# A change to a kernel

A Trainium2 kernel in Tile. Each change is traced through the code before it is run; then its result is given, and at the end why.

## The inputs

From the reference program:

~~~python
D_MODEL = 1024
BATCH = 1
SEQ = 512
DEPTH = 2
DEC_BATCH = 1
DEC_SEQ = 32
PAST_LEN = 128
CHUNK = 64
N_MIXERS = 2
N_CONV = (DEPTH + 1) // 2
N_ATTN = DEPTH // 2
N_HEADS = 8
HEAD_DIM = 64
V_DIM = 2 * HEAD_DIM
D_FF = 2816
CONV_WIDTH = 31
CONV_STATE = CONV_WIDTH - 1
Q_BLOCK = 128
EPS = 1e-6
FFN_RES = 0.5
kernel_name = "streaming_conformer_diffattn_hybrid"
_first_inputs = setup_inputs
~~~

The reference program's inputs, by name, type and shape:

~~~text
x_prompt: float32 [1, 512, 1024]
x_sample: float32 [1, 32, 1024]
cache_k: float32 [1, 1, 128, 16, 64]
cache_v: float32 [1, 1, 128, 8, 128]
state_conv: float32 [1, 1, 30, 1024]
ffn1_norm: float32 [2, 1024]
ffn1_w_gate: float32 [2, 1024, 2816]
ffn1_w_up: float32 [2, 1024, 2816]
ffn1_w_down: float32 [2, 2816, 1024]
mix_norm: float32 [2, 1024]
ffn2_norm: float32 [2, 1024]
ffn2_w_gate: float32 [2, 1024, 2816]
ffn2_w_up: float32 [2, 1024, 2816]
ffn2_w_down: float32 [2, 2816, 1024]
conv_w_pw1: float32 [1, 1024, 2048]
conv_b_pw1: float32 [1, 2048]
conv_w_dw: float32 [1, 31, 1024]
conv_b_dw: float32 [1, 1024]
conv_ln_g: float32 [1, 1024]
conv_ln_b: float32 [1, 1024]
conv_w_pw2: float32 [1, 1024, 1024]
conv_b_pw2: float32 [1, 1024]
attn_w_qkv: float32 [1, 1024, 3072]
attn_lambda_q1: float32 [1, 64]
attn_lambda_k1: float32 [1, 64]
attn_lambda_q2: float32 [1, 64]
attn_lambda_k2: float32 [1, 64]
attn_subln: float32 [1, 128]
attn_w_o: float32 [1, 1024, 1024]
final_norm: float32 [1024]
~~~

## The kernel

This version passes the check below.

~~~python
import math
from contextlib import ExitStack
import concourse.bass as bass
import concourse.tile as tile
from concourse import mybir
from concourse._compat import with_exitstack
from concourse.masks import make_identity
F32 = mybir.dt.float32
F32R = mybir.dt.float32r
AF = mybir.ActivationFunctionType
ALU = mybir.AluOpType
AX = mybir.AxisListType
P = 128
NPR = 512
NSM = 32
T = NPR + NSM
HT = T // 2
DM = 1024
KD = DM // P
DFF = 2816
KF = DFF // P
NH = 8
PAST = 128
CW = 31
ST = CW - 1
UE = ST + NPR + ST + NSM
EPS = 1e-6
LI = 0.8 - 0.6 * math.exp(-0.3)
BIG = -float(2.0 ** 100)
DCH = (8, 7, 7)
V_F1 = 0
V_MIX = 16
V_F2 = 32
V_FIN = 48
V_BPW1 = 56
V_BDW = 72
V_LNG = 80
V_LNB = 88
V_BPW2 = 96
V_SUB = 104
V_LAM = 105
V_DW = 109
V_BDX = V_DW + KD * CW
V_N = V_BDX + 4 * KD
SCHED = {
    False: dict(s=((3, 6, 10), (7, 10, 14), (12, 16, 20), (18, 22, 27)), vt=13, pv=31, sm=(5, 8, 12, 17),
                n=((22, 24), (34, 36)), f=(0, 0, 0), w=(4, 4, 4)),
    True: dict(s=((3, 5, 8), (6, 9, 12), (10, 13, 16), (14, 17, 20)), vt=10, pv=22, sm=(5, 7, 9, 13),
               n=((16, 18), (23, 24)), f=(0, 0, 0), w=(4, 4, 4)),
}
D_T = (0, 1, 2, 3)
P_T = (4, 5, 6, 7)
NU = (NPR + 2 * 32) // 4
NX = NU + 8
NJ = 9
@with_exitstack
def trunk_kernel(ctx, tc, xT, ckT, cv, stT, stP, wtp, vec, gu0, dn0, pw1, pw2, gu1, dn1,
                 gu2, dn2, qkv, wo, gu3, dn3, yT, kT, vT, cpT, csT):
    nc = tc.nc
    const = ctx.enter_context(tc.tile_pool(name="const", bufs=1))
    xp = ctx.enter_context(tc.tile_pool(name="xp", bufs=1))
    wraw = ctx.enter_context(tc.tile_pool(name="wraw", bufs=3))
    wsp = ctx.enter_context(tc.tile_pool(name="wsp", bufs=3))
    tp = ctx.enter_context(tc.tile_pool(name="tp", bufs=2))
    def f32(t):
        return t.bitcast(F32)
    def halves(t):
        return t.rearrange("p (a n) -> p a n", a=2)
    vecs = const.tile([P, V_N], F32, name="vecs")
    ident = const.tile([P, P], F32, name="ident")
    ones_d = const.tile([P, P], F32, name="ones_d")
    ones_e = const.tile([P, P], F32, name="ones_e")
    one_1 = const.tile([64, P], F32, name="one_1")
    eps_t = const.tile([P, 1], F32, name="eps_t")
    ones_m = const.tile([P, P], F32, name="ones_m")
    sel = const.tile([P, 64], F32, name="sel")
    neglam = const.tile([P, 1], F32, name="neglam")
    lamcol = const.tile([P, 1], F32, name="lamcol")
    subc = const.tile([P, 1], F32, name="subc")
    lprod = const.tile([64, 2], F32, name="lprod")
    lexp = const.tile([P, 2], F32, name="lexp")
    x = [xp.tile([P, T], F32, name=f"x{k}") for k in range(KD)]
    def vcol(c):
        return vecs[:, c:c + 1]
    chunks = []
    def add_rows(ap):
        for m in range(ap.shape[0]):
            chunks.append((ap[m], ap.shape[2]))
    def add_down(ap):
        for o in range(KD):
            c = 0
            for n in DCH:
                chunks.append((ap[o, :, c * P:(c + n) * P], n * P))
                c += n
    for g, d, mid in ((gu0, dn0, (pw1, pw2)), (gu1, dn1, ()), (gu2, dn2, (qkv, wo)), (gu3, dn3, ())):
        add_rows(g)
        add_down(d)
        for w in mid:
            add_rows(w)
    WMAX = 1024
    RAWB, LOOK = 3, 2
    raw_t, spl_t = {}, {}
    pos = {"load": 0, "split": 0, "get": 0}
    def w_load():
        i = pos["load"]
        if i >= len(chunks):
            return
        ap, n = chunks[i]
        t = wraw.tile([P, WMAX], F32, tag="wr", name="wr")
        nc.sync.dma_start(out=t[:, :n], in_=ap)
        raw_t[i] = t
        pos["load"] += 1
    def w_split():
        i = pos["split"]
        if i >= len(chunks):
            return
        n = chunks[i][1]
        r = raw_t.pop(i)
        hi = wsp.tile([P, WMAX], F32R, tag="whi", name="whi")
        lo = wsp.tile([P, WMAX], F32R, tag="wlo", name="wlo")
        nc.scalar.activation(out=hi[:, :n], in_=r[:, :n], func=AF.Copy)
        nc.vector.tensor_tensor(out=lo[:, :n], in0=r[:, :n], in1=f32(hi[:, :n]), op=ALU.subtract)
        spl_t[i] = (hi, lo)
        pos["split"] += 1
        w_load()
    def w_ahead(i):
        while pos["split"] <= min(i, len(chunks) - 1):
            w_split()
    def w_get(look=LOOK):
        i = pos["get"]
        pos["get"] += 1
        w_ahead(i + look)
        return spl_t.pop(i)
    def mm3(ps, w, c, xh, xl, first, last):
        hi, lo = w
        a = c * P
        wh, wl = hi[:, a:a + P], lo[:, a:a + P]
        for s in range(2):
            nc.tensor.matmul(out=ps[:, s, :HT], lhsT=wh, rhs=xh[:, s * HT:(s + 1) * HT],
                             start=first, stop=False)
        for s in range(2):
            nc.tensor.matmul(out=ps[:, s, :HT], lhsT=wh, rhs=xl[:, s * HT:(s + 1) * HT],
                             start=False, stop=False)
        for s in range(2):
            nc.tensor.matmul(out=ps[:, s, :HT], lhsT=wl, rhs=xh[:, s * HT:(s + 1) * HT],
                             start=False, stop=last)
    def pv(ps):
        return ps[:, :, :HT]
    xh, xl = {}, {}
    nst = {}
    def norm_tile(k, gc, split=True, sq=True):
        if split:
            h = xp.tile([P, T], F32R, tag=f"xh{k}", name=f"xh{k}")
            l = xp.tile([P, T], F32R, tag=f"xl{k}", name=f"xl{k}")
            nc.scalar.activation(out=h, in_=x[k], func=AF.Copy, scale=vcol(gc + k))
            nc.vector.scalar_tensor_tensor(out=l, in0=x[k], scalar=vcol(gc + k), in1=f32(h),
                                           op0=ALU.mult, op1=ALU.subtract)
            xh[k], xl[k] = h, l
        if sq:
            norm_sq(k)
    def norm_sq(k):
        if k == 0:
            nst["acc"] = tp.tile([P, T], F32, tag="acc", name="acc", bufs=1)
            nc.scalar.activation(out=nst["acc"], in_=x[k], func=AF.Square)
        else:
            sq = tp.tile([P, T], F32, tag="sq", name="sq", bufs=1)
            nc.scalar.activation(out=sq, in_=x[k], func=AF.Square)
            nc.vector.tensor_tensor(out=nst["acc"], in0=nst["acc"], in1=sq, op=ALU.add)
    def bcast_sum(ps, lhs, src, n=T):
        if n == T:
            for s in range(2):
                nc.tensor.matmul(out=ps[:, s, :HT], lhsT=lhs, rhs=src[:, s * HT:(s + 1) * HT],
                                 start=True, stop=True)
        else:
            nc.tensor.matmul(out=ps, lhsT=lhs, rhs=src, start=True, stop=True)
    def norm_fin(ps, table=AF.Silu):
        bcast_sum(ps, ones_d, nst["acc"])
        r = tp.tile([P, T], F32, tag="r", name="r", bufs=1)
        nc.scalar.activation(out=halves(r), in_=pv(ps), func=AF.Sqrt, bias=eps_t)
        if table is not None:
            nc.scalar.preload_act_table(table)
        nc.vector.reciprocal(out=r, in_=r)
        nst["r"] = r
    def split(src, h, l):
        nc.scalar.activation(out=h, in_=src, func=AF.Copy)
        nc.vector.tensor_tensor(out=l, in0=src, in1=f32(h), op=ALU.subtract)
    def proj(ps, w, last=None):
        for k in range(KD):
            mm3(ps, w, k, xh[k], xl[k], k == 0, k == KD - 1)
    def ffn(alloc, done, first=False):
        with tc.tile_pool(name="hp", bufs=1) as hp:
            hh, hl = [], []
            for m in range(KF):
                pg = alloc()
                w = w_get()
                if m == 0 and first:
                    for k in range(KD):
                        norm_sq(k)
                proj(pg, w)
                if m == 0 and not first:
                    norm_fin(alloc())
                pu = alloc()
                w = w_get()
                proj(pu, w)
                if m == 0 and first:
                    norm_fin(alloc())
                r = halves(nst["r"])
                g = tp.tile([P, T], F32, tag="g", name="g")
                u = tp.tile([P, T], F32, tag="u", name="u")
                nc.vector.tensor_tensor(out=halves(g), in0=pv(pg), in1=r, op=ALU.mult)
                nc.scalar.activation(out=g, in_=g, func=AF.Silu)
                nc.vector.tensor_tensor(out=halves(u), in0=pv(pu), in1=r, op=ALU.mult)
                nc.vector.tensor_tensor(out=g, in0=g, in1=u, op=ALU.mult)
                h = hp.tile([P, T], F32R, name=f"hh{m}")
                l = hp.tile([P, T], F32R, name=f"hl{m}")
                split(g, h, l)
                hh.append(h)
                hl.append(l)
            for o in range(KD):
                ps = alloc()
                k = 0
                for n in DCH:
                    w = w_get()
                    for c in range(n):
                        mm3(ps, w, c, hh[k], hl[k], k == 0, k == KF - 1)
                        k += 1
                nc.vector.scalar_tensor_tensor(out=halves(x[o]), in0=pv(ps), scalar=0.5, in1=halves(x[o]),
                                               op0=ALU.mult, op1=ALU.add)
                done(o)
    def conv(alloc, next_gc):
        with tc.tile_pool(name="cp", bufs=1) as cp, \
             tc.tile_pool(name="dp", bufs=1, space=bass.MemoryType.DRAM) as dp:
            conv_body(alloc, next_gc, cp, dp)
    def conv_body(alloc, next_gc, cp, dp):
        NO = UE - ST
        taps = []
        u_t, c_t, x_t = {}, {}, {}
        wt = {}
        wtn = [0]
        def ct(tag, shape, dt=F32, bufs=1):
            return cp.tile(shape, dt, tag=tag, name=tag, bufs=bufs)
        def wt_load():
            i = wtn[0]
            if i < 4 * len(P_T):
                t = ct("wt", [P, NJ * P], bufs=4)
                nc.sync.dma_start(out=t, in_=wtp[i])
                wt[i] = t
                wtn[0] += 1
        def pop(n):
            for _ in range(min(n, len(taps))):
                taps.pop(0)()
        def queue_taps(j):
            e = u_t[j]
            acc = []
            def tap(t):
                if t == 0:
                    acc.extend((ct(f"c{j}", [P, NO]), ct(f"d{j}", [P, NO])))
                    c_t[j] = acc[0]
                a = acc[t % 2]
                wcol = vcol(V_DW + j * CW + t)
                if t == 0:
                    nc.scalar.activation(out=a, in_=e[:, t:t + NO], func=AF.Identity, scale=wcol, bias=vcol(V_BDW + j))
                elif t == 1:
                    nc.scalar.activation(out=a, in_=e[:, t:t + NO], func=AF.Copy, scale=wcol)
                else:
                    nc.vector.scalar_tensor_tensor(out=a, in0=e[:, t:t + NO], scalar=wcol, in1=a,
                                                   op0=ALU.mult, op1=ALU.add)
            tap(0)
            tap(1)
            for t in range(2, CW):
                taps.append(lambda t=t: tap(t))
            taps.append(lambda: nc.vector.tensor_tensor(out=acc[0], in0=acc[0], in1=acc[1], op=ALU.add))
        def segs(j, dst):
            c = c_t[j]
            if j in D_T:
                return [(dst[:, 0:NPR], c[:, 0:NPR]), (dst[:, NPR:T], c[:, NPR + ST:NO])]
            out = []
            for d0, d1, n0, n1 in ((0, NPR, 0, 128), (NPR, T, 136, 144)):
                out.append((dst[:, d0:d1].rearrange("q (n p) -> q n p", p=4),
                            c[:, :, n0:n1].rearrange("q p n -> q n p")))
            return out
        def pw1_pair(j, first):
            pg = alloc()
            proj(pg, w_get())
            if first:
                norm_fin(alloc(), AF.Sigmoid)
            r = halves(nst["r"])
            a = tp.tile([P, T], F32, tag="u", name="a")
            g = tp.tile([P, T], F32, tag="g", name="g")
            nc.vector.tensor_tensor(out=halves(g), in0=pv(pg), in1=r, op=ALU.mult)
            nc.scalar.activation(out=g, in_=g, func=AF.Sigmoid, bias=vcol(V_BPW1 + KD + j))
            pop(5)
            pa = alloc()
            proj(pa, w_get())
            nc.vector.tensor_tensor(out=halves(a), in0=pv(pa), in1=r, op=ALU.mult)
            if j in D_T:
                e = ct(f"u{j}", [P, UE])
                nc.gpsimd.memset(e[:, 0:ST], 0.0)
                nc.gpsimd.dma_start(out=e[:, ST + NPR:2 * ST + NPR], in_=stT[:, j, :])
                for d0, s0, n in ((ST, 0, NPR), (2 * ST + NPR, NPR, NSM)):
                    nc.vector.scalar_tensor_tensor(out=e[:, d0:d0 + n], in0=a[:, s0:s0 + n],
                                                   scalar=vcol(V_BPW1 + j), in1=g[:, s0:s0 + n],
                                                   op0=ALU.add, op1=ALU.mult)
                nc.gpsimd.dma_start(out=cpT[:, j, :], in_=e[:, NPR:NPR + ST])
                nc.gpsimd.dma_start(out=csT[:, j, :], in_=e[:, UE - ST:UE])
                u_t[j] = e
                queue_taps(j)
            else:
                e = ct(f"u{j}", [P, 4, NU])
                nc.gpsimd.dma_start(out=e[:, :, 128:136], in_=stP[:, j])
                for d0, s0, n in ((0, 0, 128), (136, NPR, 8)):
                    nc.vector.scalar_tensor_tensor(out=e[:, :, d0:d0 + n].rearrange("q s n -> q n s"),
                                                   in0=a[:, s0:s0 + 4 * n].rearrange("q (n s) -> q n s", s=4),
                                                   scalar=vcol(V_BPW1 + j),
                                                   in1=g[:, s0:s0 + 4 * n].rearrange("q (n s) -> q n s", s=4),
                                                   op0=ALU.add, op1=ALU.mult)
                d = dp.tile([4, 4, 32, NU], F32, tag="du", name="du", bufs=2)
                for q in range(4):
                    nc.sync.dma_start(out=d[q].rearrange("s c n -> c s n"), in_=e[32 * q:32 * q + 32])
                xt = ct("X", [P, 4, NX], bufs=3)
                nc.gpsimd.memset(xt[:, :, 0:8], 0.0)
                nc.sync.dma_start(out=xt[:, :, 8:NX], in_=d.rearrange("g s c n -> (s c) g n"))
                x_t[j] = xt
                cs = ct("cs", [P, 64], bufs=2)
                for z, n0 in ((0, 120), (32, 136)):
                    nc.gpsimd.tensor_copy(out=cs[:, z:z + 32].rearrange("q (n s) -> q n s", s=4),
                                          in_=e[:, :, n0:n0 + 8].rearrange("q s n -> q n s"))
                nc.gpsimd.dma_start(out=cpT[:, j, :], in_=cs[:, 2:32])
                nc.gpsimd.dma_start(out=csT[:, j, :], in_=cs[:, 34:64])
            pop(5)
        def pconv(j):
            ps = alloc()
            xt = x_t.pop(j)
            cv_sb = ct("cvP", [P, 4, NU], bufs=2)
            b = 4 * P_T.index(j)
            for q in range(4):
                o = ps[:, q % 2, (q // 2) * 256:(q // 2) * 256 + NU]
                w = wt.pop(b + q)
                for t in range(NJ):
                    nc.tensor.matmul(out=o, lhsT=w[:, t * P:(t + 1) * P], rhs=xt[:, q, t:t + NU],
                                     start=t == 0, stop=t == NJ - 1)
                wt_load()
            for q in range(4):
                o = ps[:, q % 2, (q // 2) * 256:(q // 2) * 256 + NU]
                nc.scalar.activation(out=cv_sb[:, q, :], in_=o, func=AF.Identity, bias=vcol(V_BDX + 4 * j + q))
            d = dp.tile([4, 4, 32, NU], F32, tag="dc", name="dc", bufs=2)
            nc.sync.dma_start(out=d.rearrange("g p c n -> (p c) g n"), in_=cv_sb)
            c = ct(f"c{j}", [P, 4, NU])
            for q in range(4):
                nc.sync.dma_start(out=c[32 * q:32 * q + 32], in_=d[q].rearrange("p c n -> c p n"))
            c_t[j] = c
        dtl = {}
        mu = ct("mu", [P, T])
        sde = ct("sde", [P, T])
        sqe = ct("sqe", [P, T])
        def center(j, eng):
            t = ct(f"d{j}", [P, T])
            for (o, i_), (m, _) in zip(segs(j, t), segs(j, mu)):
                eng.tensor_tensor(out=o, in0=i_, in1=m, op=ALU.subtract)
            dtl[j] = t
        def square(j, accum):
            t = dtl[j]
            q = ct("sqc", [P, T], bufs=2)
            nc.scalar.activation(out=q, in_=t, func=AF.Square)
            if accum == 0:
                nc.gpsimd.tensor_copy(out=sde, in_=t)
                nc.gpsimd.tensor_copy(out=sqe, in_=q)
            elif accum == 1:
                nc.gpsimd.tensor_tensor(out=sde, in0=sde, in1=t, op=ALU.add)
                nc.gpsimd.tensor_tensor(out=sqe, in0=sqe, in1=q, op=ALU.add)
            return q
        def acc_mm(ps, src, first, last):
            for s in range(2):
                nc.tensor.matmul(out=ps[:, s, :HT], lhsT=ones_d, rhs=src[:, s * HT:(s + 1) * HT],
                                 start=first, stop=last)
        for _ in range(4):
            wt_load()
        csum = ct("csum", [P, T])
        for j in range(KD):
            pw1_pair(j, j == 0)
            if j == P_T[2]:
                pconv(P_T[0])
                pop(10)
        while len(taps) > 2 * (CW - 1):
            pop(1)
        for n, j in enumerate(D_T[:2]):
            for o, i_ in segs(j, csum):
                if n == 0:
                    nc.gpsimd.tensor_copy(out=o, in_=i_)
                else:
                    nc.gpsimd.tensor_tensor(out=o, in0=o, in1=i_, op=ALU.add)
        pconv(P_T[1])
        pop(12)
        pm = alloc()
        for s in range(2):
            nc.tensor.matmul(out=pm[:, s, :HT], lhsT=ones_m, rhs=csum[:, s * HT:(s + 1) * HT], start=True, stop=True)
        nc.scalar.activation(out=halves(mu), in_=pv(pm), func=AF.Copy)
        center(D_T[0], nc.gpsimd)
        center(D_T[1], nc.gpsimd)
        center(P_T[0], nc.gpsimd)
        while len(taps) > CW - 1:
            pop(1)
        pconv(P_T[2])
        square(D_T[0], 0)
        square(D_T[1], 1)
        center(D_T[2], nc.gpsimd)
        center(P_T[1], nc.gpsimd)
        pop(12)
        pconv(P_T[3])
        square(P_T[0], 1)
        square(D_T[2], 1)
        square(P_T[1], 1)
        pop(len(taps))
        late = (P_T[2], D_T[3], P_T[3])
        pd = alloc()
        pq = alloc()
        for n, j in enumerate(late):
            center(j, nc.vector)
            q = square(j, 2)
            if n == 1:
                acc_mm(pd, sde, False, False)
                acc_mm(pq, sqe, False, False)
            acc_mm(pd, dtl[j], n == 0, n == len(late) - 1)
            acc_mm(pq, q, n == 0, n == len(late) - 1)
        d2 = ct("csum", [P, T])
        rs = ct("mu", [P, T])
        nb = ct("sde", [P, T])
        nc.scalar.activation(out=halves(d2), in_=pv(pd), func=AF.Square)
        nc.scalar.preload_act_table(AF.Sqrt)
        nc.vector.tensor_tensor(out=halves(rs), in0=pv(pq), in1=halves(d2), op=ALU.subtract)
        nc.scalar.activation(out=rs, in_=rs, func=AF.Sqrt, bias=eps_t)
        nc.scalar.preload_act_table(AF.Silu)
        nc.vector.reciprocal(out=rs, in_=rs)
        nc.vector.scalar_tensor_tensor(out=halves(nb), in0=pv(pd), scalar=-1.0, in1=halves(rs),
                                       op0=ALU.mult, op1=ALU.mult)
        yh, yl = [], []
        def y_lo(j):
            l = ct(f"c{j}", [P, T], F32R)
            nc.vector.tensor_tensor(out=l, in0=dtl[j], in1=f32(yh[j]), op=ALU.subtract)
            yl.append(l)
        for j in range(KD):
            t = dtl[j]
            nc.vector.tensor_tensor(out=t, in0=t, in1=rs, op=ALU.mult)
            nc.vector.tensor_tensor(out=t, in0=t, in1=nb, op=ALU.add)
            if j:
                y_lo(j - 1)
            nc.scalar.activation(out=t, in_=t, func=AF.Silu, scale=vcol(V_LNG + j), bias=vcol(V_LNB + j))
            h = ct(f"u{j}", [P, T], F32R)
            nc.scalar.activation(out=h, in_=t, func=AF.Copy)
            yh.append(h)
        y_lo(KD - 1)
        pss = [alloc() for _ in range(4)]
        for k in range(KD):
            if k % 2 == 0:
                w = w_get()
            for q in range(4):
                mm3(pss[q], w, (k % 2) * 4 + q, yh[k], yl[k], k == 0, k == KD - 1)
        def fin(o, ps):
            nc.vector.scalar_tensor_tensor(out=halves(x[o]), in0=pv(ps), scalar=vcol(V_BPW2 + o),
                                           in1=halves(x[o]), op0=ALU.add, op1=ALU.add)
        for o in range(4):
            fin(o, pss[o])
        for o in range(4):
            norm_tile(o, next_gc)
        for o in range(4, KD):
            ps = alloc()
            w = w_get()
            for k in range(KD):
                mm3(ps, w, k, yh[k], yl[k], k == 0, k == KD - 1)
            fin(o, ps)
            norm_tile(o, next_gc)
    def attn(mm, at, done):
        with tc.tile_pool(name="ap", bufs=1) as ap:
            attn_body(mm, at, done, ap)
    def attn_body(mm, at, done, ap):
        sc = 0.125
        st = {}
        oh, ol = {}, {}
        def A(tag, shape, dt=F32, bufs=1):
            return ap.tile(shape, dt, tag=tag, name=tag, bufs=bufs)
        pl = at()
        nc.vector.tensor_tensor(out=lprod[:, 0:1], in0=vecs[0:64, V_LAM:V_LAM + 1],
                                in1=vecs[0:64, V_LAM + 1:V_LAM + 2], op=ALU.mult)
        nc.vector.tensor_tensor(out=lprod[:, 1:2], in0=vecs[0:64, V_LAM + 2:V_LAM + 3],
                                in1=vecs[0:64, V_LAM + 3:V_LAM + 4], op=ALU.mult)
        nc.tensor.matmul(out=pl[:, 0:2], lhsT=one_1, rhs=lprod, start=True, stop=True)
        nc.scalar.activation(out=lexp, in_=pl[:, 0:2], func=AF.Exp)
        nc.vector.scalar_tensor_tensor(out=neglam, in0=lexp[:, 1:2], scalar=-LI, in1=lexp[:, 0:1],
                                       op0=ALU.add, op1=ALU.subtract)
        nc.vector.memset(lamcol, 1.0)
        for p0 in (32, 96):
            nc.vector.tensor_copy(out=lamcol[p0:p0 + 32, :], in_=neglam[p0:p0 + 32, :])
        nc.vector.tensor_scalar(out=subc, in0=vcol(V_SUB), scalar1=1.0 - LI, scalar2=None, op0=ALU.mult)
        ck = A("ck", [P, NH * PAST])
        cvt = A("cv", [P, NH * P])
        nc.gpsimd.dma_start(out=ck, in_=ckT)
        nc.gpsimd.dma_start(out=cvt, in_=cv)
        def fin_q(h):
            ps = st.pop(("m", h, 0))
            qf = tp.tile([P, T], F32, tag="g", name="qf")
            nc.vector.tensor_tensor(out=halves(qf), in0=pv(ps), in1=halves(nst["r"]), op=ALU.mult)
            qh, ql = A("qh", [P, NPR], F32R, 2), A("ql", [P, NPR], F32R, 2)
            split(qf[:, :NPR], qh, ql)
            qz = A("qz", [P, 64], F32, 2)
            nc.gpsimd.memset(qz, 0.0)
            nc.gpsimd.tensor_copy(out=qz[0:64, 0:32], in_=qf[0:64, NPR:T])
            nc.gpsimd.tensor_copy(out=qz[64:128, 32:64], in_=qf[64:128, NPR:T])
            st[h] = {"qh": qh, "ql": ql, "qz": qz}
        def fin_k(h):
            ps = st.pop(("m", h, 1))
            kf = tp.tile([P, T], F32, tag="u", name="kf")
            nc.vector.tensor_tensor(out=halves(kf), in0=pv(ps), in1=halves(nst["r"]), op=ALU.mult)
            nc.gpsimd.dma_start(out=kT[:, h, :], in_=kf)
            kh, kl = A("kh", [P, NPR], F32R, 2), A("kl", [P, NPR], F32R, 2)
            split(kf[:, :NPR], kh, kl)
            ks = A("ks", [P, NSM], F32, 2)
            nc.gpsimd.tensor_copy(out=ks, in_=kf[:, NPR:T])
            st[h].update(ks=ks, kh=kh, kl=kl)
        def fin_v(h):
            ps = st.pop(("m", h, 2))
            vf = tp.tile([P, T], F32, tag="g", name="vf")
            nc.vector.tensor_tensor(out=halves(vf), in0=pv(ps), in1=halves(nst["r"]), op=ALU.mult)
            nc.gpsimd.dma_start(out=vT[:, h, :], in_=vf)
            st[h]["vf"] = vf
        def vtrans(h):
            d = st[h]
            p = at()
            for i in range(4):
                nc.tensor.transpose(p[:, i * P:(i + 1) * P], d["vf"][:, i * P:(i + 1) * P], ident)
            vh, vl = A("vh", [P, NPR], F32R, 2), A("vl", [P, NPR], F32R, 2)
            split(p, vh, vl)
            p2 = at()
            nc.tensor.transpose(p2[0:NSM, 0:P], d["vf"][:, NPR:T], ident)
            vs = A("vs", [P, P], F32, 2)
            nc.scalar.activation(out=vs[0:NSM, :], in_=p2[0:NSM, 0:P], func=AF.Copy)
            d.update(vh=vh, vl=vl, vs=vs)
        def small(tag):
            return tp.tile([P, 2], F32, tag=tag, name=tag, bufs=3)
        def sm_a(srcs, n, e):
            m = len(srcs)
            mx, nm, sm = small("mx"), small("nm"), small("sm")
            for c, p in enumerate(srcs):
                nc.vector.reduce_max(out=mx[:, c:c + 1], in_=p, axis=AX.X)
            nc.vector.tensor_scalar(out=nm[:, :m], in0=mx[:, :m], scalar1=-sc, scalar2=None, op0=ALU.mult)
            for c, p in enumerate(srcs):
                nc.scalar.activation(out=e[c][:, :n], in_=p, func=AF.Exp, scale=sc,
                                     bias=nm[:, c:c + 1], accum_out=sm[:, c:c + 1])
            return sm
        def s_a(h, i):
            d = st[h]
            n = P * (i + 1)
            p = [at(), at()]
            for c in range(2):
                pr = slice(c * 64, c * 64 + 64)
                qs = slice(i * P, i * P + P)
                for z, (a, b) in enumerate((("qh", "kh"), ("qh", "kl"), ("ql", "kh"))):
                    nc.tensor.matmul(out=p[c][:, :n], lhsT=d[a][pr, qs], rhs=d[b][pr, :n],
                                     start=z == 0, stop=z == 2)
                nc.vector.memset(p[c][0:64, n - 64:n], BIG)
            e = [A(f"e{c}", [P, 512], F32, 2) for c in range(2)]
            sm = sm_a([p[0][:, :n], p[1][:, :n]], n, e)
            d["s", i] = (e, sm)
        def s_b(h, i):
            d = st[h]
            n = P * (i + 1)
            e, sm = d.pop(("s", i))
            cf = small("cf")
            nc.vector.reciprocal(out=cf, in_=sm)
            nc.vector.tensor_tensor(out=cf[:, 1:2], in0=cf[:, 1:2], in1=neglam, op=ALU.mult)
            nc.scalar.activation(out=e[1][:, :n], in_=e[1][:, :n], func=AF.Copy, scale=cf[:, 1:2])
            nc.vector.scalar_tensor_tensor(out=e[0][:, :n], in0=e[0][:, :n], scalar=cf[:, 0:1], in1=e[1][:, :n],
                                           op0=ALU.mult, op1=ALU.add)
            d["a", i] = e[0]
        def atr(h, i):
            d = st[h]
            a = d.pop(("a", i))
            n = i + 1
            p = at()
            for kb in range(n):
                nc.tensor.transpose(p[:, kb * P:(kb + 1) * P], a[:, kb * P:(kb + 1) * P], ident)
            if i == 0:
                d["aT"] = [A(f"aT{z}", [P, 4 * 416], F32R) for z in range(2)]
            src = p[:, :n * P].rearrange("q (b n) -> q b n", n=P)
            th, tl = [t.rearrange("q (x n) -> q x n", n=P)[:, i:i + 3 * i + 1:3, :] if i else
                      t.rearrange("q (x n) -> q x n", n=P)[:, 0:1, :] for t in d["aT"]]
            nc.scalar.activation(out=th, in_=src, func=AF.Copy)
            nc.vector.tensor_tensor(out=tl, in0=src, in1=f32(th), op=ALU.subtract)
        def pvs(h):
            d = st[h]
            p = at()
            th, tl = d["aT"]
            for kb in range(4):
                q = slice(kb * P, NPR)
                ks = slice(kb * P, (kb + 1) * P)
                aq = slice(kb * 512, kb * 384 + NPR)
                for z, (a, b) in enumerate(((d["vh"], th), (d["vh"], tl), (d["vl"], th))):
                    nc.tensor.matmul(out=p[:, q], lhsT=a[:, ks], rhs=b[:, aq],
                                     start=(kb == 0 and z == 0), stop=(kb == 3 and z == 2))
            if "of" not in d:
                d["of"] = A("of", [P, T], F32, 3)
            nc.scalar.activation(out=d["of"][:, :NPR], in_=p, func=AF.Copy)
        def ss_a(j):
            p = at()
            for a in range(2):
                d = st[2 * j + a]
                rows = slice(64 * a, 64 * a + 64)
                nc.tensor.matmul(out=p[rows, 0:PAST], lhsT=d["qz"], rhs=ck[:, (2 * j + a) * PAST:(2 * j + a + 1) * PAST],
                                 start=True, stop=True)
                nc.tensor.matmul(out=p[rows, PAST:PAST + NSM], lhsT=d["qz"], rhs=d["ks"],
                                 start=True, stop=True)
            n = PAST + NSM
            e = A("es", [P, n])
            st["s"] = (e, sm_a([p[:, :n]], n, [e]))
        def ss_b(j):
            e, sm = st.pop("s")
            cf = small("cf")
            nc.vector.reciprocal(out=cf[:, 0:1], in_=sm[:, 0:1])
            nc.vector.tensor_tensor(out=cf[:, 0:1], in0=cf[:, 0:1], in1=lamcol, op=ALU.mult)
            nc.vector.tensor_scalar(out=e, in0=e, scalar1=cf[:, 0:1], scalar2=None, op0=ALU.mult)
            st["e"] = e
        def st_(j):
            e = st.pop("e")
            p = at()
            nc.tensor.matmul(out=p[:, 0:64], lhsT=e[:, 0:PAST], rhs=sel, start=True, stop=True)
            nc.tensor.matmul(out=p[0:NSM, 64:128], lhsT=e[:, PAST:PAST + NSM], rhs=sel, start=True, stop=True)
            aT = A("aTs", [P, 128])
            nc.vector.tensor_copy(out=aT[:, 0:64], in_=p[:, 0:64])
            nc.vector.tensor_copy(out=aT[0:NSM, 64:128], in_=p[0:NSM, 64:128])
            st["aTs"] = aT
        def sv_(j):
            aT = st.pop("aTs")
            p = at()
            for a in range(2):
                h = 2 * j + a
                o = p[:, a * NSM:(a + 1) * NSM]
                nc.tensor.matmul(out=o, lhsT=cvt[:, h * P:(h + 1) * P],
                                 rhs=aT[:, 32 * a:32 * a + 32], start=True, stop=False)
                nc.tensor.matmul(out=o, lhsT=st[h]["vs"][0:NSM, :],
                                 rhs=aT[0:NSM, 64 + 32 * a:96 + 32 * a], start=False, stop=True)
            for a in range(2):
                d = st[2 * j + a]
                if "of" not in d:
                    d["of"] = A("of", [P, T], F32, 3)
                nc.vector.tensor_copy(out=d["of"][:, NPR:T], in_=p[:, a * NSM:(a + 1) * NSM])
        def hn_a(h):
            d = st[h]
            of = d["of"]
            sq = tp.tile([P, T], F32, tag="acc", name="sqo", bufs=1)
            nc.scalar.activation(out=sq, in_=of, func=AF.Square)
            y = tp.tile([P, T], F32, tag="sq", name="rv", bufs=1)
            z = A("rz", [P, T])
            for c in range(2):
                p = at()
                nc.tensor.matmul(out=p[:, :HT], lhsT=ones_e, rhs=sq[:, c * HT:(c + 1) * HT], start=True, stop=True)
                nc.scalar.activation(out=z[:, c * HT:(c + 1) * HT], in_=p[:, :HT], func=AF.Identity, bias=eps_t)
            nc.scalar.activation(out=y, in_=z, func=AF.Ln)
            nc.scalar.activation(out=y, in_=y, func=AF.Exp, scale=-0.5)
            nc.vector.scalar_tensor_tensor(out=z, in0=z, scalar=-0.5, in1=y, op0=ALU.mult, op1=ALU.mult)
            d["n"] = (y, z)
        def hn_b(h):
            d = st.pop(h)
            of = d["of"]
            y, z = d["n"]
            nc.vector.tensor_tensor(out=z, in0=z, in1=y, op=ALU.mult)
            nc.vector.scalar_tensor_tensor(out=y, in0=z, scalar=1.5, in1=y, op0=ALU.add, op1=ALU.mult)
            nc.vector.scalar_tensor_tensor(out=of, in0=of, scalar=subc, in1=y, op0=ALU.mult, op1=ALU.mult)
            oh[h], ol[h] = A(f"oh{h}", [P, T], F32R), A(f"ol{h}", [P, T], F32R)
            split(of, oh[h], ol[h])
        ev = []
        def at_step(t, f, *a):
            ev.append((t, len(ev), f, a))
        w0 = pos["get"]
        for h in range(NH):
            b = 24 * h + 16
            c = SCHED[h == NH - 1]
            for i, ts in enumerate(c["s"]):
                for t, f in zip(ts, (s_a, s_b, atr)):
                    at_step(b + t, f, h, i)
            at_step(b + c["vt"], vtrans, h)
            at_step(b + c["pv"], pvs, h)
            if h % 2:
                for t, f in zip(c["sm"], (ss_a, ss_b, st_, sv_)):
                    at_step(b + t, f, h // 2)
                for g, ts in enumerate(c["n"]):
                    for t, f in zip(ts, (hn_a, hn_b)):
                        at_step(b + t, f, h - 1 + g)
            for i, f in enumerate((fin_q, fin_k, fin_v)):
                at_step(24 * h + 8 * i + 8 + c["f"][i], f, h)
                at_step(24 * h + 8 * i + c["w"][i], w_ahead, w0 + 3 * h + i + LOOK)
        ev.sort(key=lambda e: (e[0], e[1]))
        now = [0]
        def run_due(lim):
            while ev and ev[0][0] <= lim:
                _, _, f, a = ev.pop(0)
                f(*a)
        def step():
            now[0] += 1
            run_due(now[0])
        for h in range(NH):
            for t in range(3):
                ps = mm()
                st["m", h, t] = ps
                w = w_get(0)
                for k in range(KD):
                    mm3(ps, w, k, xh[k], xl[k], k == 0, k == KD - 1)
                    if k == KD - 1:
                        if h == 0 and t == 0:
                            norm_fin(mm(), None)
                            nc.scalar.preload_act_table_set("natural_log_exp_and_others")
                    step()
        ps2 = [mm(), mm()]
        w2 = [w_get(), w_get(1)]
        for kr in (range(NH - 2), range(NH - 2, NH - 1), range(NH - 1, NH)):
            if kr[0] == NH - 1:
                run_due(10 ** 6)
            for o in range(2):
                for k in kr:
                    while k not in oh:
                        step()
                    mm3(ps2[o], w2[o], k, oh[k], ol[k], k == 0, k == NH - 1)
                    step()
        for o in range(KD):
            if o < 2:
                ps = ps2[o]
            else:
                ps = mm()
                w = w_get()
                for k in range(NH):
                    mm3(ps, w, k, oh[k], ol[k], k == 0, k == NH - 1)
            nc.vector.tensor_tensor(out=halves(x[o]), in0=pv(ps), in1=halves(x[o]), op=ALU.add)
            done(o)
    def final(al):
        def done(o):
            sq = tp.tile([P, T], F32, tag="sq", name="sq", bufs=1)
            if o == 0:
                nst["acc"] = tp.tile([P, T], F32, tag="acc", name="acc", bufs=1)
                nc.scalar.activation(out=nst["acc"], in_=x[o], func=AF.Square)
            else:
                nc.scalar.activation(out=sq, in_=x[o], func=AF.Square)
                if o < KD - 1:
                    nc.vector.tensor_tensor(out=nst["acc"], in0=nst["acc"], in1=sq, op=ALU.add)
            nst["last"] = sq
            nc.scalar.activation(out=x[o], in_=x[o], func=AF.Copy, scale=vcol(V_FIN + o))
        ffn(al, done)
        with tc.tile_pool(name="yp", bufs=1) as yp:
            ps = al()
            for s, src in ((0, nst["acc"]), (1, nst["last"])):
                for z in range(2):
                    nc.tensor.matmul(out=ps[:, z, :HT], lhsT=ones_d, rhs=src[:, z * HT:(z + 1) * HT],
                                     start=s == 0, stop=s == 1)
            r = tp.tile([P, T], F32, tag="r", name="r", bufs=1)
            nc.scalar.activation(out=halves(r), in_=pv(ps), func=AF.Sqrt, bias=eps_t)
            nc.vector.reciprocal(out=r, in_=r)
            for k in range(KD):
                e = nc.gpsimd if k in (2, 5) else nc.vector
                t = yp.tile([P, T], F32, name=f"y{k}")
                e.tensor_tensor(out=t, in0=x[k], in1=r, op=ALU.mult)
                (nc.sync if k % 2 else nc.scalar).dma_start(out=yT[:, k, :], in_=t)
    with tc.manual_schedule():
        nc.scalar.preload_act_table(AF.Silu)
        nc.sync.dma_start(out=vecs, in_=vec)
        for k in range(KD):
            nc.sync.dma_start(out=x[k], in_=xT[:, k, :])
            if k == 0:
                w_load()
        for _ in range(RAWB - 1):
            w_load()
        make_identity(nc, ident)
        nc.vector.memset(ones_d, 1.0 / DM)
        nc.vector.memset(ones_e, 1.0 / P)
        nc.vector.memset(one_1, 1.0)
        nc.vector.memset(eps_t, EPS)
        nc.vector.memset(ones_m, 1.0 / (2 * P))
        nc.vector.memset(sel, 0.0)
        for a in range(2):
            for c in range(2):
                p0 = 64 * a + 32 * c
                nc.vector.tensor_copy(out=sel[p0:p0 + 32, 32 * a:32 * a + 32], in_=ident[p0:p0 + 32, p0:p0 + 32])
        for k in range(KD):
            norm_tile(k, V_F1, sq=False)
            if k == 0:
                w_split()
        def psum(n, shape, pool, tag, bufs):
            def f():
                return pool.tile(shape, F32, tag=tag, name=tag, bufs=bufs)
            return f
        with tc.tile_pool(name="psa", bufs=4, space=bass.MemoryType.PSUM) as pp:
            al = psum(4, [P, 2, 512], pp, "a", 4)
            ffn(al, lambda o: norm_tile(o, V_MIX), True)
            conv(al, V_F2)
            ffn(al, lambda o: norm_tile(o, V_F1 + KD))
            ffn(al, lambda o: norm_tile(o, V_MIX + KD))
        with tc.tile_pool(name="psb", bufs=2, space=bass.MemoryType.PSUM) as pp:
            attn(psum(2, [P, 2, 512], pp, "m", 2), psum(4, [P, 512], pp, "t", 4), lambda o: norm_tile(o, V_F2 + KD))
        with tc.tile_pool(name="psc", bufs=4, space=bass.MemoryType.PSUM) as pp:
            al = psum(4, [P, 2, 512], pp, "c", 4)
            final(al)
def _stripes(w, order=None):
    import numpy as np
    k, m = w.shape
    a = w.reshape(k // P, P, m // P, P).transpose(2, 1, 0, 3).reshape(m // P, P, (k // P) * P)
    return a if order is None else a[np.asarray(order)]
def kernel(**inputs):
    import numpy as np
    import concourse.bacc as bacc
    from concourse.bass_utils import run_bass_kernel_spmd
    I = {n: np.asarray(v) for n, v in inputs.items()}
    def cols(v):
        return np.asarray(v).reshape(-1, P).T
    def feat(a):
        return np.asarray(a).reshape(a.shape[0], KD, P).transpose(2, 1, 0)
    pad = [np.concatenate([I[n][0], np.zeros(64, I[n].dtype)])[:, None]
           for n in ("attn_lambda_q1", "attn_lambda_k1", "attn_lambda_q2", "attn_lambda_k2")]
    dw = I["conv_w_dw"][0].T.reshape(KD, P, CW).transpose(1, 0, 2).reshape(P, KD * CW)
    bd = I["conv_b_dw"][0].reshape(KD, 4, 1, 32)
    bdx = np.broadcast_to(bd, (KD, 4, 4, 32)).transpose(2, 3, 0, 1).reshape(P, KD * 4)
    stp = np.concatenate([np.zeros((2, DM), np.float32), I["state_conv"][0, 0]], axis=0)
    stp = stp.reshape(8, 4, KD, P).transpose(3, 2, 1, 0)
    wd = I["conv_w_dw"][0].reshape(CW, KD, 4, 32)
    wtp = np.zeros((len(P_T), 4, P, NJ * P), np.float32)
    ar = np.arange(32)
    for n, t in enumerate(P_T):
        for j in range(NJ):
            for a in range(4):
                for b in range(4):
                    k = 4 * j + a - b - 2
                    if 0 <= k < CW:
                        for q in range(4):
                            wtp[n, q, a * 32 + ar, j * P + b * 32 + ar] = wd[k, t, q]
    wtp = wtp.reshape(4 * len(P_T), P, NJ * P)
    vec = np.concatenate([cols(I["ffn1_norm"]), cols(I["mix_norm"]), cols(I["ffn2_norm"]),
                          cols(I["final_norm"]), cols(I["conv_b_pw1"]), cols(I["conv_b_dw"]),
                          cols(I["conv_ln_g"]), cols(I["conv_ln_b"]), cols(I["conv_b_pw2"]),
                          cols(I["attn_subln"])] + pad + [dw, bdx], axis=1)
    x = np.concatenate([I["x_prompt"][0], I["x_sample"][0]], axis=0)
    pair = [i for j in range(KD) for i in (j + KD, j)]
    trip = [i for j in range(NH) for i in (j, j + NH, j + 2 * NH)]
    def gate_up(n, i):
        g, u = _stripes(I[n + "_w_gate"][i]), _stripes(I[n + "_w_up"][i])
        return np.stack([g, u], axis=1).reshape(2 * KF, P, DM)
    w2 = I["conv_w_pw2"][0]
    pw2 = np.concatenate([w2[:, :512].reshape(4, 2, P, 512).transpose(0, 2, 1, 3).reshape(4, P, DM),
                          _stripes(w2[:, 512:])])
    arr = {
        "xT": feat(x),
        "ckT": I["cache_k"][0, 0].reshape(PAST, NH, P).transpose(2, 1, 0).reshape(P, NH * PAST),
        "cv": I["cache_v"][0, 0].reshape(PAST, NH * P),
        "stT": feat(I["state_conv"][0, 0]),
        "stP": stp, "wtp": wtp,
        "vec": vec,
        "gu0": gate_up("ffn1", 0), "dn0": _stripes(I["ffn1_w_down"][0]),
        "pw1": _stripes(I["conv_w_pw1"][0], pair), "pw2": pw2,
        "gu1": gate_up("ffn2", 0), "dn1": _stripes(I["ffn2_w_down"][0]),
        "gu2": gate_up("ffn1", 1), "dn2": _stripes(I["ffn1_w_down"][1]),
        "qkv": _stripes(I["attn_w_qkv"][0], trip), "wo": _stripes(I["attn_w_o"][0]),
        "gu3": gate_up("ffn2", 1), "dn3": _stripes(I["ffn2_w_down"][1]),
    }
    arr = {n: np.ascontiguousarray(v) for n, v in arr.items()}
    outs = {"yT": [P, KD, T], "kT": [P, NH, T], "vT": [P, NH, T], "cpT": [P, KD, ST], "csT": [P, KD, ST]}
    nc = bacc.Bacc("TRN2", target_bir_lowering=False, num_devices=1)
    aps = {n: nc.dram_tensor(n, v.shape, mybir.dt.from_np(v.dtype), kind="ExternalInput").ap() for n, v in arr.items()}
    aps.update({n: nc.dram_tensor(n, s, F32, kind="ExternalOutput").ap() for n, s in outs.items()})
    with tile.TileContext(nc) as tc:
        trunk_kernel(tc, **aps)
    res = run_bass_kernel_spmd(nc, [arr], core_ids=[0]).results[0]
    def tok(a):
        return np.ascontiguousarray(np.asarray(a).transpose(2, 1, 0).reshape(a.shape[2], -1))
    y, k, v = tok(res["yT"]), tok(res["kT"]), tok(res["vT"])
    return (y[None, :NPR], y[None, NPR:],
            k[:NPR].reshape(1, 1, NPR, 2 * NH, 64), v[:NPR].reshape(1, 1, NPR, NH, P),
            tok(res["cpT"])[None, None],
            k[NPR:].reshape(1, 1, NSM, 2 * NH, 64), v[NPR:].reshape(1, 1, NSM, NH, P),
            tok(res["csT"])[None, None])
~~~

## The check

Each version is built for the chip and then run in the instruction-level simulator with its race detector on. The run must end, and the outputs must be finite and agree with the reference within bounds. A version can fail by a data race, a semaphore race, a deadlock, NaN or inf, wrong values, a read of memory that it has not written, or a refusal by the build. The simulator fills memory that was never written with NaN and refuses most reads of bytes that still belong to an earlier tile. Tile gives a tile its slot at its first write; tiles of one tag take their slots in the order in which the code first writes them, while other ready work may be reordered; a deadlock over slots is found when the kernel is built.

## Change 1, to the kernel above

~~~diff
--- before.py
+++ after.py
@@ -73,6 +73,7 @@
     one_1 = const.tile([64, P], F32, name="one_1")
     eps_t = const.tile([P, 1], F32, name="eps_t")
     ones_m = const.tile([P, P], F32, name="ones_m")
+    selq = const.tile([P, 4, P], F32, name="selq")
     sel = const.tile([P, 64], F32, name="sel")
     neglam = const.tile([P, 1], F32, name="neglam")
     lamcol = const.tile([P, 1], F32, name="lamcol")
@@ -173,6 +174,29 @@
                                  start=True, stop=True)
         else:
             nc.tensor.matmul(out=ps, lhsT=lhs, rhs=src, start=True, stop=True)
+    QT = T // 4
+    def quarter_sum(ps, lhs, src, first=True, last=True):
+        for g in range(4):
+            nc.tensor.matmul(out=ps[32 * g:32 * g + 32, 0:QT], lhsT=lhs[:, 0:32], rhs=src[:, g * QT:(g + 1) * QT],
+                             start=first, stop=last)
+    def quarter_bcast(ps, src):
+        for g in range(4):
+            nc.tensor.matmul(out=ps[:, g // 2, (g % 2) * QT:(g % 2 + 1) * QT], lhsT=selq[:, g, :], rhs=src,
+                             start=True, stop=True)
+    def quarter_rsqrt(dst, src, table):
+        nc.scalar.activation(out=dst, in_=src, func=AF.Sqrt, bias=eps_t)
+        if table is not None:
+            nc.scalar.preload_act_table(table)
+        nc.vector.reciprocal(out=dst, in_=dst)
+    def norm_fast(alloc, srcs, table):
+        p = alloc()
+        for i, src in enumerate(srcs):
+            quarter_sum(p[:, 0, :], ones_d, src, i == 0, i == len(srcs) - 1)
+        r4 = tp.tile([P, QT], F32, tag="r4", name="r4", bufs=1)
+        quarter_rsqrt(r4, p[:, 0, 0:QT], table)
+        pb = alloc()
+        quarter_bcast(pb, r4)
+        return pb
     def norm_fin(ps, table=AF.Silu):
         bcast_sum(ps, ones_d, nst["acc"])
         r = tp.tile([P, T], F32, tag="r", name="r", bufs=1)
@@ -190,20 +214,24 @@
     def ffn(alloc, done, first=False):
         with tc.tile_pool(name="hp", bufs=1) as hp:
             hh, hl = [], []
-            for m in range(KF):
+            def gate_up(m):
                 pg = alloc()
                 w = w_get()
                 if m == 0 and first:
                     for k in range(KD):
                         norm_sq(k)
                 proj(pg, w)
-                if m == 0 and not first:
+                if m == 0 and not first or m == 1 and first:
                     norm_fin(alloc())
+                    if m == 1:
+                        evict(0, *held.pop())
                 pu = alloc()
-                w = w_get()
-                proj(pu, w)
+                proj(pu, w_get())
                 if m == 0 and first:
-                    norm_fin(alloc())
+                    held.append((pg, pu))
+                else:
+                    evict(m, pg, pu)
+            def evict(m, pg, pu):
                 r = halves(nst["r"])
                 g = tp.tile([P, T], F32, tag="g", name="g")
                 u = tp.tile([P, T], F32, tag="u", name="u")
@@ -216,6 +244,9 @@
                 split(g, h, l)
                 hh.append(h)
                 hl.append(l)
+            held = []
+            for m in range(KF):
+                gate_up(m)
             for o in range(KD):
                 ps = alloc()
                 k = 0
@@ -283,7 +314,9 @@
             pg = alloc()
             proj(pg, w_get())
             if first:
-                norm_fin(alloc(), AF.Sigmoid)
+                pb = norm_fast(alloc, [nst["acc"]], AF.Sigmoid)
+                nst["r"] = tp.tile([P, T], F32, tag="r", name="r", bufs=1)
+                nc.scalar.activation(out=halves(nst["r"]), in_=pv(pb), func=AF.Copy)
             r = halves(nst["r"])
             a = tp.tile([P, T], F32, tag="u", name="a")
             g = tp.tile([P, T], F32, tag="g", name="g")
@@ -353,6 +386,7 @@
         mu = ct("mu", [P, T])
         sde = ct("sde", [P, T])
         sqe = ct("sqe", [P, T])
+        sqn = [0]
         def center(j, eng):
             t = ct(f"d{j}", [P, T])
             for (o, i_), (m, _) in zip(segs(j, t), segs(j, mu)):
@@ -360,7 +394,8 @@
             dtl[j] = t
         def square(j, accum):
             t = dtl[j]
-            q = ct("sqc", [P, T], bufs=2)
+            sqn[0] += 1
+            q = tp.tile([P, T], F32, tag=("sq", "acc")[sqn[0] % 2], name="sqc", bufs=1)
             nc.scalar.activation(out=q, in_=t, func=AF.Square)
             if accum == 0:
                 nc.gpsimd.tensor_copy(out=sde, in_=t)
@@ -375,64 +410,69 @@
                                  start=first, stop=last)
         for _ in range(4):
             wt_load()
-        csum = ct("csum", [P, T])
+        def shift():
+            pm = alloc()
+            c = c_t[D_T[0]]
+            for o, src in ((pm[:, 0, 0:HT], c[:, 0:HT]), (pm[:, 1, 0:NPR - HT], c[:, HT:NPR]),
+                           (pm[:, 1, NPR - HT:HT], c[:, NPR + ST:NO])):
+                nc.tensor.matmul(out=o, lhsT=ones_m, rhs=src, start=True, stop=True)
+            nc.scalar.activation(out=halves(mu), in_=pv(pm), func=AF.Copy)
+        def taps_left(n):
+            while len(taps) > n * (CW - 1):
+                pop(1)
         for j in range(KD):
             pw1_pair(j, j == 0)
-            if j == P_T[2]:
+            if j == 4:
+                taps_left(3)
+                shift()
+                center(D_T[0], nc.gpsimd)
+            elif j == 5:
+                square(D_T[0], 0)
+            elif j == 6:
                 pconv(P_T[0])
                 pop(10)
-        while len(taps) > 2 * (CW - 1):
-            pop(1)
-        for n, j in enumerate(D_T[:2]):
-            for o, i_ in segs(j, csum):
-                if n == 0:
-                    nc.gpsimd.tensor_copy(out=o, in_=i_)
-                else:
-                    nc.gpsimd.tensor_tensor(out=o, in0=o, in1=i_, op=ALU.add)
+                taps_left(2)
+                center(D_T[1], nc.gpsimd)
+        square(D_T[1], 1)
         pconv(P_T[1])
+        center(P_T[0], nc.gpsimd)
         pop(12)
-        pm = alloc()
-        for s in range(2):
-            nc.tensor.matmul(out=pm[:, s, :HT], lhsT=ones_m, rhs=csum[:, s * HT:(s + 1) * HT], start=True, stop=True)
-        nc.scalar.activation(out=halves(mu), in_=pv(pm), func=AF.Copy)
-        center(D_T[0], nc.gpsimd)
-        center(D_T[1], nc.gpsimd)
-        center(P_T[0], nc.gpsimd)
-        while len(taps) > CW - 1:
-            pop(1)
         pconv(P_T[2])
-        square(D_T[0], 0)
-        square(D_T[1], 1)
+        square(P_T[0], 1)
+        pop(10)
+        taps_left(1)
         center(D_T[2], nc.gpsimd)
         center(P_T[1], nc.gpsimd)
-        pop(12)
+        pop(4)
         pconv(P_T[3])
-        square(P_T[0], 1)
         square(D_T[2], 1)
         square(P_T[1], 1)
+        pop(12)
+        center(P_T[2], nc.gpsimd)
+        square(P_T[2], 1)
         pop(len(taps))
-        late = (P_T[2], D_T[3], P_T[3])
-        pd = alloc()
-        pq = alloc()
-        for n, j in enumerate(late):
-            center(j, nc.vector)
-            q = square(j, 2)
-            if n == 1:
-                acc_mm(pd, sde, False, False)
-                acc_mm(pq, sqe, False, False)
-            acc_mm(pd, dtl[j], n == 0, n == len(late) - 1)
-            acc_mm(pq, q, n == 0, n == len(late) - 1)
-        d2 = ct("csum", [P, T])
-        rs = ct("mu", [P, T])
-        nb = ct("sde", [P, T])
-        nc.scalar.activation(out=halves(d2), in_=pv(pd), func=AF.Square)
+        pst = alloc()
+        center(D_T[3], nc.vector)
+        q = square(D_T[3], 2)
+        for i, src in enumerate((dtl[D_T[3]], q)):
+            quarter_sum(pst[:, i, :], ones_d, src, True, False)
+        for i, src in enumerate((sde, sqe)):
+            quarter_sum(pst[:, i, :], ones_d, src, False, False)
         nc.scalar.preload_act_table(AF.Sqrt)
-        nc.vector.tensor_tensor(out=halves(rs), in0=pv(pq), in1=halves(d2), op=ALU.subtract)
-        nc.scalar.activation(out=rs, in_=rs, func=AF.Sqrt, bias=eps_t)
-        nc.scalar.preload_act_table(AF.Silu)
-        nc.vector.reciprocal(out=rs, in_=rs)
-        nc.vector.scalar_tensor_tensor(out=halves(nb), in0=pv(pd), scalar=-1.0, in1=halves(rs),
-                                       op0=ALU.mult, op1=ALU.mult)
+        center(P_T[3], nc.vector)
+        q = square(P_T[3], 2)
+        for i, src in enumerate((dtl[P_T[3]], q)):
+            quarter_sum(pst[:, i, :], ones_d, src, False, True)
+        d2, rs4, nb4 = ct("del2", [P, QT]), ct("rs4", [P, QT]), ct("nb4", [P, QT])
+        nc.scalar.activation(out=d2, in_=pst[:, 0, 0:QT], func=AF.Square)
+        nc.vector.tensor_tensor(out=rs4, in0=pst[:, 1, 0:QT], in1=d2, op=ALU.subtract)
+        quarter_rsqrt(rs4, rs4, AF.Silu)
+        nc.vector.scalar_tensor_tensor(out=nb4, in0=pst[:, 0, 0:QT], scalar=-1.0, in1=rs4, op0=ALU.mult, op1=ALU.mult)
+        rs, nb = ct("mu", [P, T]), ct("sde", [P, T])
+        for dst, src in ((rs, rs4), (nb, nb4)):
+            p = alloc()
+            quarter_bcast(p, src)
+            nc.scalar.activation(out=halves(dst), in_=pv(p), func=AF.Copy)
         yh, yl = [], []
         def y_lo(j):
             l = ct(f"c{j}", [P, T], F32R)
@@ -743,18 +783,10 @@
             nc.scalar.activation(out=x[o], in_=x[o], func=AF.Copy, scale=vcol(V_FIN + o))
         ffn(al, done)
         with tc.tile_pool(name="yp", bufs=1) as yp:
-            ps = al()
-            for s, src in ((0, nst["acc"]), (1, nst["last"])):
-                for z in range(2):
-                    nc.tensor.matmul(out=ps[:, z, :HT], lhsT=ones_d, rhs=src[:, z * HT:(z + 1) * HT],
-                                     start=s == 0, stop=s == 1)
-            r = tp.tile([P, T], F32, tag="r", name="r", bufs=1)
-            nc.scalar.activation(out=halves(r), in_=pv(ps), func=AF.Sqrt, bias=eps_t)
-            nc.vector.reciprocal(out=r, in_=r)
+            pb = norm_fast(al, [nst["acc"], nst["last"]], None)
             for k in range(KD):
-                e = nc.gpsimd if k in (2, 5) else nc.vector
                 t = yp.tile([P, T], F32, name=f"y{k}")
-                e.tensor_tensor(out=t, in0=x[k], in1=r, op=ALU.mult)
+                nc.vector.tensor_tensor(out=halves(t), in0=pv(pb), in1=halves(x[k]), op=ALU.mult)
                 (nc.sync if k % 2 else nc.scalar).dma_start(out=yT[:, k, :], in_=t)
     with tc.manual_schedule():
         nc.scalar.preload_act_table(AF.Silu)
@@ -770,7 +802,10 @@
         nc.vector.memset(ones_e, 1.0 / P)
         nc.vector.memset(one_1, 1.0)
         nc.vector.memset(eps_t, EPS)
-        nc.vector.memset(ones_m, 1.0 / (2 * P))
+        nc.vector.memset(ones_m, 1.0 / P)
+        nc.gpsimd.memset(selq, 0.0)
+        for g in range(4):
+            nc.gpsimd.memset(selq[32 * g:32 * g + 1, g, :], 1.0)
         nc.vector.memset(sel, 0.0)
         for a in range(2):
             for c in range(2):
~~~

### Trace

1. The hunks, in order.
- `selq` [128,4,128] fp32, new in `const`.
- `QT` = 136 and four helpers: PSUM outputs by quadrant, new `tp` tag `r4`.
- `ffn`: with `first`, the eviction of m=0 moves into m=1; PSUM tag "a", 4 slots of 2 banks.
- `pw1_pair`: `norm_fast` replaces `norm_fin`; tags "a", "r".
- `square`: `q` moves to `tp` tags "sq" and "acc", one slot each.
- `csum` goes; `shift()` builds `mu` from tile 0; centring and squares are reordered; statistics go to `pst`, `del2`, `rs4`, `nb4`, then tags "mu", "sde".
- `final`: `norm_fast`; the products read `pv(pb)` on VectorE.
- `ones_m` = 1/128; `selq` is set by GpSimd memsets.

2. `ffn` with `first`: do five tiles of tag "a" need to live in four slots? First writes in order: pg0 (1), pu0 (2), pg1 (3), the `norm_fin` tile (4). Then `evict(0, *held.pop())` reads pg0 and pu0, and only afterwards `pu = alloc()` and `proj(pu, w_get())` write the fifth tile. The eviction needs `r`, from the fourth tile, which has its slot. TensorE stalls at pu1 only on ScalarE and VectorE work that does not need pu1. The weights for pu1 come from `w_split` calls that wait on earlier work only. No cycle forms. `held` is bound before the loop, and `hh` is appended in the order 0, 1, 2. At m=1, `evict(1, ...)` uses the same `nst["r"]`. At m=21, and for `first` false, the order is the old one.

3. `quarter_sum`: do the four groups wipe each other's bits? Outputs are partitions 0-31, 32-63, 64-95, 96-127, columns 0:136 of one bank, each with `start=first`. The Trainium skill, "PSUM — Partial Sum Buffer", states that a first matmul clears bits over the bank only on the quadrants it writes, that groups in different quadrants are independent, and that different column tiles may use one bank together. Each matmul has K=128, M=32, so all share one row tile and differ in column tile. With two sources, i=0 starts all four quadrants and i=1 adds in each. For `pst`, index 0 and index 1 are separate banks; each gets one start round and two adding rounds. The accumulation holds.

4. Is the output start partition 96 legal? The Trainium skill, "TensorE: Matmul & The Clock Gate", allows tile positions at 0, 32, 64 and 96 and takes the column from the output's start partition; it reports a 4×4 packing as measured. It also quotes a remark that quadrant 3 of the weight bus table is unsupported, which concerns bus selection. The operands are plain fp32, not float32r. Whether the builder adds its own limit is not in the printed lines.

5. `quarter_bcast`: out[m, n] = sum over k of `selq[k, g, m]` × `src[k, n]` = `src[32g, n]`, the value for token 136g+n. All 128 partitions of `r4` are written from fully written PSUM columns 0:136, so zero weights meet finite numbers. Placement: g=0 bank 0 columns 0:136, g=1 bank 0 136:272, g=2 and g=3 the same in bank 1; with HT = 272 this is token order under `halves`. The second start in a bank clears bits, not data, and nothing accumulates afterwards. `selq` is zeroed whole, then one partition at 0, 32, 64, 96 is set to 1; Tile tracks the write after write.

6. `pw1_pair(0)`: pg, p, pb, pa are four slots. The old `r` tile was last read in the previous `ffn`, so the new one gets the single slot. `nst["acc"]` is read by `quarter_sum` at j=0, long before the first `square` at j=5 claims that tag.

7. Tap counts. Each direct tile queues 29 taps plus the final add, 30 = CW-1. Each pair pops 5+5; at j=0 the first pop finds nothing. Left after j=0: 25; j=1: 45; j=2: 65; j=3: 85; j=4: 75. `taps_left(3)` pops nothing, and 45 are done, past the 30 of tile 0, so `shift()` reads a finished `c0`. After j=5: 65; j=6: 55; `pop(10)`: 45, so 75 are done and tile 1 (60) is finished before `center(D_T[1])`. After j=7: 35; `pop(12)`: 23; `pop(10)`: 13; 107 done covers tile 2 (90). `pop(len(taps))` precedes `center(D_T[3])`. Each `center` of a direct tile reuses tag `d{j}` after the final add has read `acc[1]`, so the slot comes free.

8. `shift()`: NO = 574, NPR-HT = 240. Sources 0:272, 272:512, 542:574 have widths 272, 240, 32, equal to the outputs, and fill `pv(pm)`. `mu` is only a shift: the variance is E[t²] - E[t]² and `nb` removes E[t], both over 1024 channels through `ones_d`. The mean of 128 channels lies close to the full mean, so the subtraction loses little.

9. Coverage of the statistics. `sde` and `sqe` take tiles 0 (copy), 1, 4, 2, 5, 6; the matmuls add tiles 3 and 7 directly. All eight appear once. Each `center(P_T[n])` follows its `pconv`: 4 at j=6, then 5, 6, 7 in order. Each `square` follows its `center`.

10. Single-slot `q`: calls 1 to 8 use "acc", "sq" alternately. Calls 1 to 6 are freed by the GpSimd copy or add written in the same call. Call 7 ("acc") is read by its `quarter_sum`, call 8 ("sq") waits only for call 6. Later `norm_tile(0)` takes "acc" after those matmuls. Every release depends on earlier code.

11. Tail of the convolution. `pst[:, 0]` is read by ScalarE (`d2`) and later by VectorE (`nb4`), which depends on `rs4` and so on `d2`; same-bank pairs of two engines are serialised by Tile. Each instruction has one PSUM input. `rs` takes tag "mu" after `center(P_T[3])`, `nb` takes "sde" after its sum. The Square after the Sqrt preload belongs to the cheap functions or costs a table load only. The removed blocks carried no hand-written waits.

12. `final`: `nst["last"]` is the square of tile 7 and `nst["acc"]` holds tiles 0 to 6, as before. GpSimd has no PSUM access, and the choice of `nc.gpsimd` is removed with `nc.vector.tensor_tensor(out=halves(t), in0=pv(pb), ...)`. Legal.

13. SBUF per partition: `selq` +2048 B, `r4` +544 B, permanent. The `ffn` peak: const about 5.9 KiB, `xp` 24×2176 = 51 KiB, `wraw` 12, `wsp` 24, `tp` 7×2176+544 plus small tiles, about 15.8 KiB, `hp` 44×2176 = 93.5 KiB; about 202 KiB against roughly 208. In `cp`, `csum` and two `sqc` go (6528 B), three tiles of 544 B come, so that phase shrinks. The attention pool is about 88 KiB, below `hp`.

14. Weighing. No fault follows from the printed lines. The riskiest new access is the matmul into `ps[32 * g:32 * g + 32, 0:QT]` at g=3 with four open groups in one bank; the per-quadrant `start=first` closes the accumulation, and partition 96 is a listed position. The five-tile stretch is closed by `evict(0, *held.pop())`. The residual risk is a build refusal. The version is expected to pass.

Verdict before the run: it passes the check (chance of passing: 69 in 100).

### Result

The version passed the check.

## Why change 1 passed

A near version deadlocked:

~~~text
DeadlockException: Deadlock detected!
Tile wr_5695 (needed by I-5696, InstDMACopy from kernel.py::111) is waiting for a slot of tag 'wr' (without tag= or offset=, a tile's tag is its name) of pool 'wraw' (bufs=3); all of that tag's slots are held by wr_5057, wr_5205, wr_5269.
Tile d2_5608 (needed by I-5611, InstActivation from kernel.py::467) is waiting for a slot of tag 'd2' (without tag= or offset=, a tile's tag is its name) of pool 'cp' (bufs=1); all of that tag's slots are held by d2_5489.
If the tiles on a line above must be live at the same time, raise bufs= for their tag or give some of them another tag.
  line 898, in kernel: with tile.TileContext(nc) as tc:
~~~

From that version to this one:

~~~diff
--- before.py
+++ after.py
@@ -464,5 +464,5 @@
         for i, src in enumerate((dtl[P_T[3]], q)):
             quarter_sum(pst[:, i, :], ones_d, src, False, True)
-        d2, rs4, nb4 = ct("d2", [P, QT]), ct("rs4", [P, QT]), ct("nb4", [P, QT])
+        d2, rs4, nb4 = ct("del2", [P, QT]), ct("rs4", [P, QT]), ct("nb4", [P, QT])
         nc.scalar.activation(out=d2, in_=pst[:, 0, 0:QT], func=AF.Square)
         nc.vector.tensor_tensor(out=rs4, in0=pst[:, 1, 0:QT], in1=d2, op=ALU.subtract)
~~~

The weakest place is the tag of the squared mean in the tail of `conv_body`. `ct` uses its first argument as the tag, with `bufs=1`, and the convolution already owns the family `d{j}`: `center` writes `t = ct(f"d{j}", [P, T])` and stores it in `dtl[j]`. For j=2 that tag is "d2". The local variable `d2` invites the same string, and the near version used it.

The deciding rule comes from the code and the message: with `bufs=1`, a tile waits for the slot of its tag until the holder's last access, read or write, has run. `dtl[2]` is read by `nc.vector.tensor_tensor(out=t, in0=t, in1=rs, op=ALU.mult)` and by `y_lo`, which need `rs`, hence `rs4`, hence `in1=d2`. The Square into `d2` cannot get its slot, which closes the cycle: `d2_5608`, needed by the activation `I-5611`, waits on `d2_5489`, likely `dtl[2]`.

The 'wr' line is likely a consequence: a raw tile is released once both of its readers in `w_split`, the copy on ScalarE and the subtract on VectorE, have run, and the copy is queued behind the stalled Square.

`ct("del2", [P, QT])` gives the tile a tag of its own. The kernel before the change was protected by `d2 = ct("csum", [P, T])`, whose earlier holder was finished once `ones_m` had summed it. The output at partition 96 was accepted by the build; the chip is not run.

The trace in hindsight. Step 13 is false in its sums: the tiles of `const` come to about 6.3 KiB, not 5.9, and those of the attention pool `ap` to about 98 KiB, not 88, which is above the 93.5 KiB of `hp`. The peak is therefore in attention, at about 207 KiB and barely under the usable 208, not in `ffn`; the version still fits. No single step decided it: steps 2, 3, 7 and 10 closed real risks over slots, PSUM bits and tap order, and the tap counts recompute as given. The trace lists `del2` in step 1 but never tests it against the `d{j}` tags; step 11 checks only "mu" and "sde", so the nearest danger went unexamined, and step 14 names another access as riskiest. Step 4 rested on unprinted builder limits, and step 13 on an approximate usable size. The result settles both for the build, and settles step 8's accuracy within the bounds; it settles nothing about the chip.

To carry over. When a change adds a tile to a single-slot pool, expand the formatted tags of that pool, such as `f"d{j}"`, and compare the new tag with each. On a match, check that the holder's last access, read or write, neither depends on the new tile nor is queued behind an instruction that waits for it.
